# A change to a kernel

A Trainium2 kernel in Tile. Each change is traced through the code before it is run; then its result is given, and at the end why.

## The inputs

From the reference program:

~~~python
D_MODEL = 2048
BATCH = 1
SEQ = 256
DEPTH = 1
DEC_BATCH = 8
DEC_SEQ = 1
PAST_LEN = 2048
PAGE_SIZE = 128
HEAD_DIM = 64
ATT_WIDTH = D_MODEL // 2
N_Q_HEADS = ATT_WIDTH // HEAD_DIM
N_KV_HEADS = 4
GQA_GROUP = N_Q_HEADS // N_KV_HEADS
KV_WIDTH = N_KV_HEADS * HEAD_DIM
RWKV_WIDTH = D_MODEL - ATT_WIDTH
RWKV_HEADS = RWKV_WIDTH // HEAD_DIM
WINDOW = 128
BLOCK = 128
N_BUCKETS = 32
MAX_DISTANCE = 128
DECAY_LORA = 64
AAA_LORA = 64
GATE_LORA = 128
D_FF = 5504
ATT_COLS = ATT_WIDTH + 2 * KV_WIDTH
SHIFT_COLS = 3 * RWKV_WIDTH + DECAY_LORA + AAA_LORA + GATE_LORA
IN_COLS = ATT_COLS + SHIFT_COLS
RMS_EPS = 1e-5
GN_EPS = 64e-5
FFN_RES = 0.5
kernel_name = "hymba_swa_sink_rwkv7_macaron_step"
~~~

The reference program's inputs, by name, type and shape:

~~~text
x_prompt: float32 [1, 256, 2048]
x_sample: float32 [8, 1, 2048]
cache_k: float32 [1, 8, 128, 4, 64]
cache_v: float32 [1, 8, 128, 4, 64]
state_wkv: float32 [1, 8, 16, 64, 64]
state_shift: float32 [1, 8, 3328]
rel_bias: float32 [32, 16]
ffn1_norm: float32 [1, 2048]
ffn1_w_gate: float32 [1, 2048, 5504]
ffn1_w_up: float32 [1, 2048, 5504]
ffn1_w_down: float32 [1, 5504, 2048]
mix_norm: float32 [1, 2048]
w_in: float32 [1, 2048, 4864]
attn_sinks: float32 [1, 16]
shift_mu: float32 [1, 3328]
decay_w0: float32 [1, 1024]
decay_w2: float32 [1, 64, 1024]
aaa_a0: float32 [1, 1024]
aaa_a2: float32 [1, 64, 1024]
gate_g2: float32 [1, 128, 1024]
key_k: float32 [1, 1024]
key_a: float32 [1, 1024]
bonus_r_k: float32 [1, 16, 64]
ln_x_w: float32 [1, 1024]
ln_x_b: float32 [1, 1024]
w_out: float32 [1, 2048, 2048]
ffn2_norm: float32 [1, 2048]
ffn2_w_gate: float32 [1, 2048, 5504]
ffn2_w_up: float32 [1, 2048, 5504]
ffn2_w_down: float32 [1, 5504, 2048]
final_norm: float32 [2048]
~~~

## The kernel

This version passes the check below. Parts that the changes do not touch are left out, as marked.

~~~python
import math
from contextlib import ExitStack, nullcontext
import numpy as np
import concourse.bass as bass
import concourse.tile as tile
from concourse import mybir
F32 = mybir.dt.float32
F32R = mybir.dt.float32r
AF = mybir.ActivationFunctionType
ALU = mybir.AluOpType
AX = mybir.AxisListType
P = 128
NP = 256
NB = 8
T = NP + NB
D = 2048
KD = 16
FF = 5504
NF = 43
NPAIR = 8
NSH = 26
NIN = 38
HALF = (slice(0, 64), slice(64, 128))
PARTS = [8, 7, 7, 7, 7, 7]
BATCH = [2, 2, 2, 2]
CH, NRAW, NHL = 4, 6, 4
NACC, NM = 3, 5
NH, NQ, NT, NLD = 16, 8, 16, 6
ROW = 320
NWARM = 11
NGM, NKR, NUV, NTT, NBT = 10, 5, 3, 2, 5
NSTEP = 4
DWAIT = (11, 11, 11, 3)
PW = (2, 1, 3, 2, 9)
LAG = (8, 7, 7, 7)
ALPHA = math.exp(-0.5)
LKV = 26
SHARE = 14
SEQ = [('b', 0), ('b', 1), ('b', 2), ('b', 3), ('kv', 0), ('kv', 1), ('kv', 2), ('kv', 3), ('q', 0), ('q', 1), ('q', 2), ('q', 3), ('q', 4), ('q', 5), ('q', 6), ('q', 7)]
PASS = [[0,1,2,3],[4,5,6,7],[8,9,10,11,12,13,14,15]]
VG1, VGM, VG2, VGF = 0, 16, 32, 48
VMU, VKK, VKA, VA0, VRK, VLW, VLB, VSK, VSD = 64, 90, 98, 106, 114, 122, 130, 138, 154
NVEC = 155
CID, CBO, CCM, CMK = 0, 128, 256, 384
def body(tc, I, O):
    nc = tc.nc
    V, A, G, TE, SP = nc.vector, nc.scalar, nc.gpsimd, nc.tensor, nc.sync
    cnt = [0]
    big = [None]
    def uid(s):
        cnt[0] += 1
        return f"{s}{cnt[0]}"
    def tt(e, out, a, b, op):
        return e.tensor_tensor(out=out, in0=a, in1=b, op=op)
    def stt(out, a, s, b, op0, op1):
        return V.scalar_tensor_tensor(out=out, in0=a, scalar=s, in1=b, op0=op0, op1=op1)
    def ts(e, out, a, s1, op0, s2=None, op1=None):
        k = {} if op1 is None else dict(op1=op1)
        e.tensor_scalar(out=out, in0=a, scalar1=s1, scalar2=s2, op0=op0, **k)
    def act(out, in_, f, **k):
        return A.activation(out=out, in_=in_, func=f, **k)
    def bc(ap, shape):
        return ap.broadcast_to(list(shape))
    def mm(out, lhsT, rhs, start=True, stop=True, **k):
        return TE.matmul(out, lhsT, rhs, start=start, stop=stop, **k)
    def behind(i):
        tc.add_manual_dep(i.ins, big[0].ins.name, mybir.DependencyInfo(mybir.DependencyClass.NoSync, mybir.DependencyReason.SCHED_ONLY))
        return i
    tasks = []
    def tick(hold=()):
        for g in list(tasks):
            if g not in hold and next(g, tasks) is tasks:
                tasks.remove(g)
    def drain(only, hold=()):
        while any(g in only for g in tasks):
            tick(hold)
    def spawn(g):
        tasks.append(g)
        return g
    def pause(n):
        for _ in range(n):
            yield
    with ExitStack() as ctx:
        cp = ctx.enter_context(tc.tile_pool(name="cp", bufs=1))
        sp = ctx.enter_context(tc.tile_pool(name="sp", bufs=1))
        wp = ctx.enter_context(tc.tile_pool(name="wp", bufs=1))
        pp = ctx.enter_context(tc.tile_pool(name="pp", bufs=1, space=bass.MemoryType.PSUM))
        dp = ctx.enter_context(tc.tile_pool(name="dp", bufs=1, space=bass.MemoryType.DRAM))
        cur = [None]
        def blk(tag, n, dt=F32):
            t = sp.tile([P, n * ROW + (16 if tag == "y" else 0)], dt, tag=tag, bufs=1, name=uid(tag))
            return [t[:, j * ROW:j * ROW + T] for j in range(n)]
        def pairs(*rows):
            return [(t[j], t[j - 1]) for t in rows for j in range(len(t) - 1, 0, -2)]
        def tmp(shape=(P, T), dt=F32):
            pool, n = cur[0]
            return pool.tile(list(shape), dt, tag="t", bufs=n, name=uid("t"))
        def acc():
            return pp.tile([P, 512], F32, tag="acc", bufs=NACC, name=uid("acc"))
        def mp():
            return pp.tile([P, 512], F32, tag="m", bufs=NM, name=uid("m"))
        def chunk(src, n, e, ahead=True):
            w = n * P
            with tc.high_priority() if ahead else nullcontext():
                raw = wp.tile([P, CH * P], F32, tag="raw", bufs=NRAW, name=uid("raw"))
                hi = wp.tile([P, CH * P], F32R, tag="hi", bufs=NHL, name=uid("hi"))
                lo = wp.tile([P, CH * P], F32R, tag="lo", bufs=NHL, name=uid("lo"))
                SP.dma_start(raw[:, :w], src)
                A.copy(hi[:, :w], raw[:, :w])
                tt(e, lo[:, :w], raw[:, :w], hi[:, :w].bitcast(F32), ALU.subtract)
            return hi, lo
        def gemm(ps, src, xs, step=None, rng=None, ahead=True, ready=None, share=False):
            n = len(xs)
            for k0 in range(0, n, CH):
                k1 = min(n, k0 + CH)
                if rng and k0 not in rng:
                    continue
                hi, lo = ready or chunk(src[:, k0 * P:k1 * P], k1 - k0, G if share and k0 // CH % 2 else V, ahead)
                for k in range(k0, k1):
                    xh, xl = xs[k]
                    c = slice((k - k0) * P, (k - k0 + 1) * P)
                    mm(ps[:, :T], hi[:, c], xh, k == 0, False)
                    mm(ps[:, :T], hi[:, c], xl, False, False)
                    big[0] = mm(ps[:, :T], lo[:, c], xh, False, k == n - 1)
                if step:
                    step()
        vec = cp.tile([P, NVEC], F32, name="vec")
        C = cp.tile([P, 512], F32, name="C")
        ss = cp.tile([P, NSH, NB], F32, name="ss")
        ones = cp.tile([P, P], F32, name="ones")
        G.memset(ones, 1.0)
        eps = cp.tile([P, 2], F32, name="eps")
        G.memset(eps[:, 0:1], 1e-5)
        G.memset(eps[:, 1:2], 64e-5)
        act(eps[:, 0:1], eps[:, 0:1], AF.Copy)
        warm = mp()
        for _ in range(NWARM):
            mm(warm[:, :P], ones, ones)
        def vc(i):
            return vec[:, i:i + 1]
        class Norm:
            def __init__(self, col, to=None, sq=None, most=2, gains=None):
                self.gains = vec[:, col:col + KD] if gains is None else gains
                self.most, self.xs, self.sums = most, [], [[], []]
                self.to, self.sq, self.free = to, sq, []
            def split(self, x, pin=False):
                k = len(self.xs)
                g = self.gains[:, k:k + 1]
                hi, lo = self.to[k]
                keep = tc.keep_in_program_order if pin else lambda i: i
                ins = keep(act(hi, x, AF.Copy, scale=g))
                keep(stt(lo, x, g, hi.bitcast(F32), ALU.mult, ALU.subtract))
                self.xs.append((hi, lo))
                return ins
            def square(self, x, e=0, pin=False):
                if not (self.sums[0] or self.sums[1] or self.free):
                    self.free = list(self.sq)
                sq = self.free.pop(0)
                keep = tc.keep_in_program_order if pin else lambda i: i
                if e:
                    keep(tt(V, sq, x, x, ALU.mult))
                else:
                    keep(act(sq, x, AF.Square))
                self.sums[e].append(sq)
                if len(self.sums[e]) == self.most:
                    a, b, *c = self.sums[e]
                    keep(tt((G, V)[e], b, b, a, ALU.add))
                    self.sums[e] = [b, *c]
                    self.free.append(a)
            def rstd(self, r):
                ps = mp()
                p = self.sums[0] + self.sums[1]
                for i, q in enumerate(p):
                    mm(ps[:, :T], ones, q, i == 0, i == len(p) - 1)
                act(r, ps[:, :T], AF.Sqrt, scale=1.0 / D, bias=eps[:, 0:1])
                V.reciprocal(r, r)
                return r
        def early(pi):
            keep = tc.keep_in_program_order
            if pi == 1:
                keep(A.dma_start(vec, I["vec"]))
                keep(A.dma_start(C, I["cst"]))
                keep(A.dma_start(ss, I["shs"]))
        copies = [(n, c, b) for n, c in (("ks", "ck"), ("vs", "cv")) for b in range(NB)]
        def copy_one():
            n, c, b = copies.pop()
            tc.keep_in_program_order(A.dma_start(O[n][b, 0:127, :], I[c][b, 1:128, :]))
        def hblock(nf):
            h = cur[0][0].tile([P, max(PARTS), 2, ROW], F32R, tag="h", bufs=2, name=uid("h"))
            return [(h[:, k, 1, :T], h[:, k, 0, :T]) for k in reversed(range(nf))]
        def ffn(nrm, xr, gu, dn, nxt, load, begin=None, side=None, ready=None):
            rstd = None
            f0 = 0
            for pi, nf in enumerate(PARTS):
# ... lines 195 to 219 left out
                for f in range(f0 + n0 if first else f0, f0 + nf):
                    pgu = [acc(), acc()]
                    if first and f == n0:
                        sq = iter(range(KD))
                        def step():
                            for k in [x for _, x in zip(range(2), sq)]:
                                nrm.square(xr[k], k % 2, True)
# ... lines 227 to 241 left out
                    for j, pg, pu in now:
                        E = V if last else G
# ... lines 244 to 262 left out
        def first_ffn(n2):
            def load(k0):
                return n1.split(xr[k0], True)
            def nxt(o):
                n2.split(xr[o])
                n2.square(xr[o])
                A.dma_start(xsp[o], xr[o])
            with tc.tile_pool(name="f1", bufs=1) as fp:
                cur[0] = (fp, NH)
                x0 = fp.tile([P, KD + T], F32, name="x0")
# ... lines 273 to 278 left out
                for e, j0, j1 in ((A, 1, 2), (SP, 2, 4)):
                    xg = fp.tile([P, j1 - j0, T], F32, name=uid("x"))
                    e.dma_start(xg, I["xT"][:, j0:j1, :])
                    xr += [xg[:, j] for j in range(j1 - j0)]
                def more(q):
                    xg = fp.tile([P, 4, T], F32, tag="x", bufs=3, name=uid("x"))
                    tc.keep_in_program_order(A.dma_start(xg, I["xT"][:, q * 4:q * 4 + 4, :]))
                    xr.extend(xg[:, j] for j in range(4))
                ffn(n1, xr, I["gu1"], I["dn1"], nxt, load, more, None, first)
        def dec_state(fp, XR):
# ... lines 289 to 291 left out
            def bj(i):
                return bc(XR[:, i:i + 1, :], shp)
            for k in range(64 // n):
                r = slice(k * n, k * n + n)
                S, t1, t2 = (fp.tile(list(shp), F32, tag="sd", bufs=9, name=uid("sd")) for _ in range(3))
# ... lines 297 to 299 left out
                keep(tt(V, S, S, bj(1), ALU.mult))
                keep(tt(V, t2, bc(XR[:, 0, r].unsqueeze(2), shp), bj(2), ALU.mult))
                keep(tt(V, S, S, t2, ALU.subtract))
                keep(tt(V, S, S, t1, ALU.add))
                yield
                SP.dma_start(O["wkvs"][:, r, :], S)
        def mixing(n2, n3, XD, XR):
            with tc.tile_pool(name="mx", bufs=1) as mx:
                cur[0] = (mx, NT)
                return mixing_body(mx, n2, n3, XD, XR)
        def mixing_body(mx, n2, n3, XD, XR):
            def fix(shape, name):
                return mx.tile(list(shape), F32, name=name)
            def ring(shape, tag, bufs):
                return mx.tile(list(shape), F32, tag=tag, bufs=bufs, name=uid(tag))
            def load(src, shape):
                t = ring(shape, "ld", NLD)
                SP.dma_start(t, src)
                return t
            ident, bo, cm = C[:, CID:CID + P], C[:, CBO:CBO + P], C[:, CCM:CCM + P]
            msk = C[:, CMK:CMK + P]
            keep = fix((P, NP), "keep")
            G.memset(keep, 1.0)
            G.memset(keep.rearrange("p (c t) -> p c t", c=4)[:, :, 0:1], 0.0)
            shc = fix((P, NSH, NB + 1), "shc")
            wc = fix((P, NPAIR, 4), "wc")
            tw = fix((65, T), "tw")
            G.memset(tw[64:65, :], 1.0)
            rs = fix((P, T), "rs")
            PJ = [fix((P, 268), f"pj{i}") for i in range(3)]
# ... lines 330 to 337 left out
            less = fix((P, 8), "less")
            ts(V, less, half[:, 0:8], -1.0, ALU.mult, 1.0, ALU.add)
            mu = vec[:, VMU:VMU + NSH]
            ts(V, nmu, mu, -1.0, ALU.mult, 1.0, ALU.add)
            tt(V, ss, ss, bc(mu.unsqueeze(2), (P, NSH, NB)), ALU.mult)
            qd = fix((P, 2, NB, 4), "qd")
            nbat = len(BATCH)
            scr = [dp.tile([BATCH[b] * 16, 1024], F32, tag=f"sa{b}", name=f"sa{b}") for b in range(nbat)]
            mixed = [None] * 16
            have = [False]
            def win(t):
                ps = acc()
                gemm(ps, I["win"][t], n2.xs, tick, share=t >= SHARE)
                if not have[0]:
                    n2.rstd(rs)
                    have[0] = True
                return ps
            def shifted(t, d):
                ps = win(t)
                pj = PJ[t % 3]
                with tc.high_priority():
                    tt(V, pj[:, 1:1 + T], ps[:, :T], rs, ALU.mult)
                G.tensor_copy(shc[:, t, :], pj[:, NP:NP + NB + 1])
                act(d[:, :NP], pj[:, 0:NP], AF.Copy, scale=vc(VMU + t))
                A.copy(d[:, NP:], ss[:, t, :])
                stt(d, pj[:, 1:1 + T], nmu[:, t:t + 1], d, ALU.mult, ALU.add)
                return d
            la, sgl = fix((P, T), "la"), fix((P, T), "sgl")
            class Batch:
                pass
            def c4(x):
                return x[:, :NP].rearrange("p (c t) -> p c t", c=4)
            def prep(p, bt, k, xrr, xk, xv):
                lw = load(I["lw"][p], (P, 256))
                zp = mp()
                mm(zp[:, :T], lw[0:65, 0:P], tw[0:65, :])
                ap = mp()
                mm(ap[:, :T], lw[:, P:2 * P], la)
                sg, a = tmp(), tmp()
                act(sg, zp[:, :T], AF.Tanh, scale=0.5)
                ts(G, sg, sg, 0.5, ALU.mult, 0.5, ALU.add)
                act(a, ap[:, :T], AF.Tanh, scale=0.5, bias=half[:, 8 + p:9 + p])
                kk, b = tmp(), tmp()
                act(kk, xk, AF.Copy, scale=vc(VKK + p))
                act(b, kk, AF.Square)
                yield from pause(PW[0])
                nps = mp()
                mm(nps[:, :T], bo, b)
                V.reciprocal(b, nps[:, :T])
                W, Wi = tmp((P, 4, 65)), tmp((P, 4, 64))
                V.tensor_tensor_scan(Wi.rearrange("p c t -> p (c t)"), keep, sg[:, :NP], 0.0, ALU.mult, ALU.add)
                G.memset(W[:, :, 0:1], 1.0)
                act(W[:, :, 1:65], Wi, AF.Exp, scale=-ALPHA)
                act(Wi, Wi, AF.Exp, scale=ALPHA)
                tc.keep_in_program_order(act(XD[:, 1, p, :], sg[:, NP:T], AF.Exp, scale=-ALPHA))
                G.tensor_copy(wc[:, p, :], W[:, :, 64])
                yield from pause(PW[1])
                rk = tmp((P, T + 2 * NB))
                stt(b, b, 1e24, kk, ALU.min, ALU.mult)
                stt(b, a, 1.0, b, ALU.add, ALU.mult)
                act(a, a, AF.Identity, scale=half[:, p:p + 1], bias=less[:, p:p + 1])
                kx = a
                tt(V, kx, a, xk, ALU.mult)
                stt(rk[:, :T], xrr, vc(VRK + p), kx, ALU.mult, ALU.mult)
                yield
                BK, KR = ring((P, 4, 3, 64), "bk", 2), ring((P, 3, 4, 64), "kr", NKR)
# ... lines 404 to 406 left out
                s4 = (P, 4, 2, 64)
                tt(V, BK[:, :, 0:3:2, :], bc(c4(b).unsqueeze(2), s4), bc(Wi.unsqueeze(2), s4), ALU.mult)
                tt(V, BK[:, :, 1, :], c4(kx), Wi, ALU.mult)
                ts(G, XD[:, 6, p, :], kk[:, NP:T], 0.5, ALU.mult)
                for i, src in ((2, b), (3, xv), (4, kx), (5, xrr)):
                    G.tensor_copy(XD[:, i, p, :], src[:, NP:T])
                dq = rk[:, T:].rearrange("p (s b) -> p s b", s=2)
                tt(G, XD[:, 7, p, :], XD[:, 1, p, :], XD[:, 5, p, :], ALU.mult)
                tt(G, dq, XD[:, 2:5:2, p, :], bc(XD[:, 5:6, p, :], (P, 2, NB)), ALU.mult)
                vp = mp()
                for tb in range(2):
# ... lines 418 to 461 left out
                BT = ring((P, 4, P), "BT", NBT)
# ... lines 463 to 483 left out
            def newbatch(i):
                bt = Batch()
                n = BATCH[i]
                bt.i, bt.n, bt.left, bt.p0, bt.near = i, n, n, sum(BATCH[:i]), 0
                bt.KR, bt.bv = [None] * n, [None] * n
                bt.Gm = [[None, None] for _ in range(n)]
                bt.BT = [None] * n
                bt.UV = ring((P, 4, n, P), "uv", NUV)
                return bt
            def chain(bt):
# ... lines 494 to 499 left out
                X = ring((ng * nr, 32, 32), "X", 1)
                Y = ring((ng * nr, nj, 32), "Xt", 1)
                SP.dma_start(X.rearrange("p s t -> p (s t)"), bc(scr[bt.i].unsqueeze(1), (nr, ng, 1024)))
                for g in range(ng):
                    SP.dma_start(Y.rearrange("(r g) j t -> g r j t", g=ng)[g],
                                 scr[bt.i].rearrange("r (j g t) -> g r j t", g=ng, t=32)[g])
                TT = ring((P, n * 4, 64), "TT", NTT)
                for h in range(2):
                    G.memset(TT[h * 64 + 32:h * 64 + 64, :, 0:32], 0.0)
                yield from pause(DWAIT[bt.i])
                for s in range(1, 31):
                    m, w = -(-s // ng), 31 - s
                    t = ring((ng * nr, m, w), "st", 2)
                    shp = (ng * nr, m, w)
                    keep = behind if s == 1 else lambda i: i
                    keep(tt(V, t, bc(X[:, s:s + 1, s + 1:], shp), bc(Y[:, :m, s:s + 1], shp), ALU.mult))
                    tt(V, Y[:, :m, s + 1:], Y[:, :m, s + 1:], t, ALU.add)
                    if s % NSTEP == 0:
                        yield
                YT = X[:, 0:nj, :]
                V.transpose(YT, Y)
                W, PT = ring((P, n, 3, 64), "W", 1), ring((P, n, 3, 64), "PT", 1)
                TN = PT.rearrange("p k c t -> p (k c t)")[:, :n * 128].rearrange("p (m t) -> p m t", t=32)
                tt(V, TN.rearrange("p m (j g) -> p m j g", g=ng), YT.rearrange("p j (m g) -> p m j g", g=ng),
                   bc(unit.rearrange("p (j g) -> p j g", g=ng).unsqueeze(1), (P, n * 4, nj, ng)), ALU.add)
                V.transpose(TT[:, :, 32:64], TN)
                for h in range(2):
                    x = h * 64
                    V.transpose(TT[x:x + 32, :, 0:32], TN[x:x + 32])
                yield from pause(LAG[bt.i])
                ps = mp()
                for k in range(n):
# ... lines 532 to 537 left out
                for h in range(2):
                    r = slice(h * 64 + 32, h * 64 + 64)
                    A.copy(zs[r], ps[r, :n * P].rearrange("p (c t) -> p c t", t=32))
                yield
                ps = mp()
                for j in range(4 * n):
                    for h in range(2):
                        r = slice(h * 64 + 32, h * 64 + 64)
                        mm(ps[h * 64:h * 64 + 32, j * 32:j * 32 + 32], zs[r, j, :], TT[r, j, 32:64])
                for h in range(2):
                    r = slice(h * 64, h * 64 + 32)
                    A.copy(TT[r, :, 32:64], ps[r, :n * P].rearrange("p (c t) -> p c t", t=32))
                yield from pause(2)
                Ys = [yb[bt.p0 + k] for k in range(n)]
                uv = bt.UV
                N = ring((P, n, 4, 64), "N", 1)
                ub, wb = mp(), mp()
                for k in range(n):
                    for c in range(4):
                        x = (k * 4 + c) * 64
                        for h in range(2):
                            r, o = HALF[h], HALF[1 - h]
                            mm(ub[o, x:x + 64], TT[r, k * 4 + c, :], bt.KR[k][r, 2, c, :])
                            if c:
                                mm(wb[r, x:x + 64], TT[r, k * 4 + c, :], bt.KR[k][r, 0, c, :])
                v = wb[:, :n * 256].rearrange("p (k c t) -> p k c t", k=n, c=4)
                A.copy(W, v[:, :, 1:4, :])
                v = ub[:, :n * 256].rearrange("p (k c t) -> p c k t", k=n, c=4)
                for h in range(2):
                    (V.tensor_copy, A.copy)[h](uv[HALF[h], :, :, HALF[h]], v[HALF[1 - h]])
                yield from pause(2)
                pb, gb = mp(), mp()
                for k in range(n):
                    for c in range(1, 4):
                        x = (k * 3 + c - 1) * 64
                        for h in range(2):
                            r, o = HALF[h], HALF[1 - h]
                            mm(pb[o, x:x + 64], W[r, k, c - 1, :], bt.BT[k][r, c, r])
                            mm(gb[r, x:x + 64], W[r, k, c - 1, :], bt.Gm[k][h][r, c, 64:128])
                v = pb[:, :n * 192].rearrange("p (k c t) -> p k c t", k=n, c=3)
                for h in range(2):
                    A.copy(PT[HALF[h]], v[HALF[1 - h]])
                v = gb[:, :n * 192].rearrange("p (k c t) -> p k c t", k=n, c=3)
                for k in range(n):
                    tt(V, bt.KR[k][:, 1, 1:4, :], v[:, k], bt.KR[k][:, 1, 1:4, :], ALU.add)
                pN, pY = mp(), mp()
                for k in range(n):
                    for c in range(4):
                        x = (k * 4 + c) * 64
                        for h in range(2):
                            r = HALF[h]
                            mm(pN[r, x:x + 64], bt.BT[k][:, c, r], uv[:, c, k, r])
                for k in range(n):
                    for c in range(4):
                        x = (k * 4 + c) * 64
                        for h in range(2):
                            mm(pY[HALF[1 - h], x:x + 64], uv[:, c, k, HALF[h]], bt.Gm[k][h][:, c, 64:128],
                               k + c == 0, c == 0, skip_group_check=True)
                tt(V, N, pN[:, :n * 256].rearrange("p (k c t) -> p k c t", k=n, c=4),
                   bc(wc[:, bt.p0:bt.p0 + n, :].unsqueeze(3), (P, n, 4, 64)), ALU.mult)
                yield
                S = N[:, :, 0, :]
                for c in range(1, 4):
                    ps = mp()
                    for k in range(n):
                        x = (k * 4 + c) * 64
                        for h in range(2):
                            r, o = HALF[h], HALF[1 - h]
                            mm(ps[r, k * 64:k * 64 + 64], PT[r, k, c - 1, :], S[r, k])
                            mm(pY[o, x:x + 64], S[r, k], bt.KR[k][r, 1, c, :], False, True, skip_group_check=True)
                    Z, Sn = ring((P, n, 64), "Z", 2), ring((P, n, 64), "S", 3)
                    for k in range(n):
                        stt(Z[:, k], S[:, k], wc[:, bt.p0 + k, c:c + 1], N[:, k, c, :], ALU.mult, ALU.add)
                    for k in range(n):
                        stt(Sn[:, k], ps[:, k * 64:k * 64 + 64], wc[:, bt.p0 + k, c:c + 1], Z[:, k], ALU.mult, ALU.add)
                    S = Sn
                    yield
                for k in range(n):
                    for h in range(2):
                        (A.copy, V.tensor_copy)[h](Ys[k][HALF[h], :NP], pY[HALF[1 - h], k * NP:(k + 1) * NP])
                    A.copy(Ys[k][:, NP:T], XD[:, 7, bt.p0 + k, :])
                for k in range(n):
                    A.dma_start(O["wkvp"][bt.p0 + k], S[:, k])
                g2s = [load(I["g2"][bt.p0 + k], (P, P)) for k in range(n)]
                gps = []
                gs = [gnorm(Ys[k]) for k in range(n)]
                for _ in range(PW[3] + 1):
                    for g in gs:
                        next(g)
                    yield
                for k in range(n):
                    p, o = bt.p0 + k, Ys[k]
                    gp = mp()
                    mm(gp[:, :T], g2s[k], sgl)
                    stt(o, o, vc(VLW + p), bt.bv[k], ALU.mult, ALU.add)
                    stt(o, o, vc(VLB + p), gp[:, :T], ALU.add, ALU.mult)
                    mixed[p] = o
                if len(bts) == nbat and bt is bts[-1]:
                    spawn(turned())
                yield
            def turned():
                yield from pause(3)
                ps, xt = mp(), mp()
                for i in range(5):
                    TE.transpose((ps, xt)[i > 3][0:64, i % 4 * P:i % 4 * P + P], XD[:, i, :, :], ident)
                yield
                for h in range(2):
                    A.copy(XR[HALF[h], 0:4], ps[0:64].rearrange("p (c t) -> p c t", c=4)[:, :, HALF[h]])
                    A.copy(XR[HALF[h], 4], xt[0:64, HALF[h]])
                yield
            def gnorm(y):
                yp = mp()
                mm(yp[:, :T], cm, y)
                r = tmp()
                act(r, yp[:, :T], AF.Square)
                yield from pause(PW[3])
                vp = mp()
                mm(vp[:, :T], bo, r)
                act(r, vp[:, :T], AF.Sqrt, scale=1.0 / 64, bias=eps[:, 1:2])
                V.reciprocal(r, r)
                tt(V, y, yp[:, :T], r, ALU.mult)
                yield
            kT, Vt = [None] * 2, [None] * 2
            dkv = fix((P, 2, 2, NB), "dkv")
            kvn = [None] * 2
            def kvtask(w, p, xs):
                for h in range(2):
                    r = HALF[h]
                    A.dma_start(O[("kp", "vp")[w]][p, r], xs[h % len(xs)][r, P:NP])
                    G.tensor_copy(dkv[r, w, p, :], xs[h % len(xs)][r, NP:T])
                yield
                x = xs[0]
                tp = mp()
                TE.transpose(tp[0:8, 256:384], dkv[:, w, p, :], ident)
                if w:
                    for tb in range(2):
                        TE.transpose(tp[:, tb * P:(tb + 1) * P], x[:, tb * P:(tb + 1) * P], ident)
                    Vt[p] = kvb[4 + p][:, :256].rearrange("p (c t) -> p c t", c=2)
                    A.copy(Vt[p], tp[:, :256].rearrange("p (c t) -> p c t", c=2))
                if p == 0:
                    kvn[w] = tmp((8, 256))
                A.copy(kvn[w][:, p * P:(p + 1) * P], tp[0:8, 256:384])
                if p:
                    A.dma_start(O[("ks", "vs")[w]][:, 127, :], kvn[w])
            def softmax(s, mxv, sinks, n):
                nm, sm, es = (ring((P, 4), "st" + x, 6) for x in "abc")
                ts(V, nm[:, :n], mxv[:, :n], -1.0, ALU.mult)
                for j in range(n):
                    act(s[j], s[j], AF.Exp, bias=nm[:, j:j + 1], accum_out=sm[:, j:j + 1])
                w = n // len(sinks)
                for h, x in enumerate(sinks):
                    act(es[:, h * w:(h + 1) * w], nm[:, h * w:(h + 1) * w], AF.Exp, bias=x)
                tt(V, sm[:, :n], sm[:, :n], es[:, :n], ALU.add)
                V.reciprocal(sm[:, :n], sm[:, :n])
                for j in range(n):
                    if j < 2:
                        ts(V, s[j], s[j], sm[:, j:j + 1], ALU.mult)
                    else:
                        act(s[j], s[j], AF.Copy, scale=sm[:, j:j + 1])
            def attend(t, q):
                p = t // 4
                G.tensor_copy(qd[:, p, :, t % 4], q[:, NP:T])
                bs = [load(I["bias"][(2 * p + h) * 4 + t % 4], (P, 256)) for h in range(2)]
                yield
                spp = [mp(), mp()]
                for h in range(2):
                    mm(spp[h][:, 0:256], q[:, P:NP], kT[p][h][:, 0:NP])
                    mm(spp[h][:, 256:384], q[:, 0:P], kT[p][h][:, 0:P])
                sc = [(tmp((P, 256)), tmp((P, P))) for h in range(2)]
                mxv = ring((P, 4), "mxv", 6)
                for h, sps in enumerate(spp):
                    s1, s0 = sc[h]
                    head = (2 * p + h) * 4 + t % 4
                    for s, a, b, j in ((s1, sps[:, 0:256], bs[h], 0), (s0, sps[:, 256:384], bs[h][:, P:256], 1)):
                        V.tensor_tensor_reduce(out=s, in0=a, in1=b, op0=ALU.add, op1=ALU.max, scale=1.0,
                                               scalar=vc(VSK + head), accum_out=mxv[:, 2 * h + j:2 * h + j + 1])
                softmax([x for y in sc for x in y], mxv, [vc(VSK + (2 * p + h) * 4 + t % 4) for h in range(2)], 4)
                yield
                yield from pause(PW[4])
                for s1, s0 in sc:
                    tp = mp()
                    TE.transpose(tp[:, 0:P], s0, ident)
                    TE.transpose(tp[:, P:2 * P], s1[:, 0:P], ident)
                    TE.transpose(tp[:, 2 * P:3 * P], s1[:, P:256], ident)
                    A.copy(s1, tp[:, 0:256])
                    V.tensor_copy(s0, tp[:, 256:384])
                yield
                pt = sc
                op = mp()
                for h in range(2):
                    mm(op[:, h * 256:h * 256 + 256], Vt[p][:, 0, :], pt[h][0], True, False)
                    mm(op[:, h * 256 + P:h * 256 + 256], Vt[p][:, 1, :], pt[h][1], False, True)
                for h in range(2):
                    A.copy(q[HALF[h], :NP], op[HALF[h], h * 256:h * 256 + 256])
                mixed[8 + t] = q
# ... lines 733 to 735 left out
            def dec_scores(p):
                yield
                qb = qbs[p]
                G.memset(qb, 0.0)
                for h in range(2):
                    r = HALF[h]
                    G.tensor_copy(qb[r, :, h, :], qd[r, p])
                yield
                sps = mp()
                sv = sps[:, :64].rearrange("p (h x) -> p h x", h=2)
                for b in range(0, NB, 2):
                    kc = load(I["kc"][p, b // 2], (P, 2, P))
                    for j in range(2):
                        mm(sv[:, :, (b + j) * 4:(b + j) * 4 + 4], kc[:, j, :], qb[:, b + j])
                    if b % 4 == 2:
                        yield
                A.copy(sd.rearrange("p (h x) -> p h x", h=2)[:, :, p * 32:p * 32 + 32], sv)
            def dec_attend(att, scores):
# ... lines 754 to 767 left out
                mxv = ring((P, 4), "mxv", 6)
                V.tensor_tensor_reduce(out=s, in0=s2[:, 0:129], in1=bd, op0=ALU.add, op1=ALU.max, scale=1.0,
                                       scalar=vc(VSD), accum_out=mxv[:, 0:1])
                softmax([s], mxv, [vc(VSD)], 1)
# ... lines 772 to 776 left out
                pt = sd
                A.copy(pt, tp[:, 0:P])
                pn = mp()
                mm(pn[:, 0:P], ones, dg)
                od = qbs[1].rearrange("p b h i -> p (b h i)").rearrange("p (a b i) -> p a b i", a=2, i=4)
                for p in range(2):
                    for h in range(2):
                        r = HALF[h]
                        x = h * 64 + p * 32
                        tt(V, od[r, p], pn[r, x:x + 32].rearrange("p (b i) -> p b i", i=4),
                           bc(dkv[r, 1, p, :].unsqueeze(2), (64, NB, 4)), ALU.mult)
                yield
                op = mp()
# ... lines 790 to 798 left out
                for h in range(2):
                    r = HALF[h]
                    tt(V, of[r], ov[r, h, :], of[r], ALU.add)
                odv[0] = od
            shifted(0, la)
            act(tw[0:64, :], la[0:64, :], AF.Tanh)
            shifted(1, sgl)
            act(sgl, sgl, AF.Tanh, scale=0.5)
            ts(G, sgl, sgl, 0.5, ALU.mult, 0.5, ALU.add)
            bat, att, bts, scores = [], [], [], []
            for kind, i in SEQ:
                if kind == "b":
                    bt = newbatch(i)
                    for k in range(BATCH[i]):
                        p = bt.p0 + k
                        x = [shifted(2 + 3 * p + j, tmp()) for j in range(3)]
                        spawn(prep(p, bt, k, *x))
                    bat.append(spawn(chain(bt)))
                    bts.append(bt)
                    if len(bat) == len(BATCH):
                        A.dma_start(O["sh"], shc)
                elif kind == "kv":
                    w, p = i // 2, i % 2
                    ps = win(LKV + i)
                    if w:
                        xs = (tmp(),)
                        with tc.high_priority():
                            tt(V, xs[0], ps[:, :T], rs, ALU.mult)
                    else:
                        xs = (kvb[2 * p], kvb[2 * p + 1])
                        kT[p] = xs
                        for h in range(2):
                            G.memset(xs[h][HALF[1 - h], :], 0.0)
                            with tc.high_priority():
                                tt(V, xs[h][HALF[h], :], ps[HALF[h], :T], rs[HALF[h], :], ALU.mult)
                    spawn(kvtask(w, p, xs))
                else:
                    ps = win(LKV + 4 + i)
                    q = ob[i]
                    with tc.high_priority():
                        stt(q, ps[:, :T], 0.125, rs, ALU.mult, ALU.mult)
                    att.append(spawn(attend(i, q)))
                    if i % 4 == 3:
                        scores.append(spawn(dec_scores(i // 4)))
                    if len(att) == 8:
                        att.append(spawn(dec_attend(list(att), scores)))
            n2.xs = None
            xr = blk("x1", 8) + blk("x0", 8)
            for o in range(KD):
                SP.dma_start(xr[o], xsp[o])
            def split(i, to):
                hi, lo = to
                n = T if i < 8 else NP
                A.copy(hi[:, :n], mixed[i][:, :n])
                tt((G, V)[i % 2], lo[:, :n], mixed[i][:, :n], hi[:, :n].bitcast(F32), ALU.subtract)
                mixed[i] = (hi, lo)
            def need(ks):
                return [g for i, g in enumerate(bat) if any(k // 2 == i for k in ks)] + (att[:8] if max(ks) > 7 else [])
            k0 = 0
            late = []
            n3.to = pairs(blk("y", 8, F32R))
            for pi, ks in enumerate(PASS):
                drain(need(ks))
                if ks[0] > 7:
                    late.append(blk("kv", 6, F32R))
                to = pairs(*(late + xs4[:2] if ks[0] > 7 else xs4[pi:pi + 1]))
                with tc.high_priority():
                    for k, t in zip(ks, to):
                        split(k, t)
                if ks[0] > 7:
                    drain(att)
                    with tc.high_priority():
                        for k in ks:
                            hi, lo = mixed[k]
                            src = odv[0][:, (k - 8) // 4, :, k % 4]
                            A.copy(hi[:, NP:], src)
                            tt((G, V)[k % 2], lo[:, NP:], src, hi[:, NP:].bitcast(F32), ALU.subtract)
                for o in range(KD):
                    ps = acc()
                    gemm(ps, I["wout"][o, :, k0 * P:(k0 + len(ks)) * P], [mixed[k] for k in ks], tick)
                    with tc.high_priority():
                        tt(V, xr[o], ps[:, :T], xr[o], ALU.add)
                    if pi == len(PASS) - 1 and o < CH:
                        n3.split(xr[o])
                for k in ks:
                    mixed[k] = None
                k0 += len(ks)
            drain(list(tasks))
            n3.to += pairs(blk("o", 8, F32R), *late, *xs4[:2])
            return xr
        def second_ffn(n3, xr, XR):
            fin = Norm(VGF, most=3)
            def load(k):
                if k >= CH:
                    n3.split(xr[k], True)
            with tc.tile_pool(name="f2", bufs=1) as fp:
                cur[0] = (fp, NH)
                ys = [fp.tile([P, 4, T], F32, tag="y", bufs=4, name=uid("y")) for _ in range(4)]
                rt = fp.tile([88, 48], F32, name="rt")
                sq = fp.tile([P, NQ, T], F32, name="sq")
                n3.sq = fin.sq = [sq[:, j] for j in range(NQ)]
                def nxt(o):
                    fin.square(xr[o])
                    if o == 0:
                        act(rt[:, 7:8], fin.sums[0][0][0:88, 0:1], AF.Sqrt)
                    act(ys[o // 4][:, o % 4], xr[o], AF.Copy, scale=vc(VGF + o))
                side = dec_state(fp, XR)
                ffn(n3, xr, I["gu2"], I["dn2"], nxt, load, None, side)
                assert next(side, side) is side
                p = fin.sums[0]
                sm, rp, hot = mp(), mp(), mp()
                for i, q in enumerate(p):
                    for j in range(3):
                        mm(sm[0:88, j:j + 1], q[:, j * 88:j * 88 + 88], ones[:, 0:1], i + j == 0, i == 1, skip_group_check=True)
                for _ in range(3):
                    mm(hot[:, :P], ones, p[1][:, :P])
                act(rt[:, 0:3], sm[0:88, 0:3], AF.Sqrt, scale=1.0 / D, bias=eps[0:88, 0:1])
                V.reciprocal(rt[:, 0:3], rt[:, 0:3])
                for j in range(3):
                    mm(rp[:, j * 88:j * 88 + 88], bc(rt[:, j:j + 1], (88, P)), C[0:88, CID:CID + 88])
                rb, again = tmp(), mp()
                for j in range(3):
                    mm(again[:, j * 88:j * 88 + 88], bc(rt[:, j:j + 1], (88, P)), C[0:88, CID:CID + 88])
                A.copy(rb, again[:, :T])
                for i, (e, o, n) in enumerate(((V, 0, 1), (V, 1, 1), (V, 2, 2), (V, 4, 4), (G, 8, 1), (V, 9, 2), (G, 11, 1), (V, 12, 3), (G, 15, 1))):
                    y = ys[o // 4][:, o % 4:o % 4 + n]
                    r = rb if e is G else rp[:, :T]
                    tt(e, y, y, bc(r.unsqueeze(1), (P, n, T)), ALU.mult)
                    (SP, A)[i % 2].dma_start(O["yT"][:, o:o + n, :], y)
        xsp = [dp.tile([P, T], F32, tag=f"xsp{o}", name=f"xsp{o}") for o in range(KD)]
        xs4 = [blk(f"x{i}", 8, F32R) for i in (3, 2, 1, 0)]
        kvb, ob, yb = blk("kv", 6), blk("o", 8), blk("y", 8)
        n2, n3 = Norm(VGM, pairs(*xs4), ob), Norm(VG2)
        first_ffn(n2)
        with tc.tile_pool(name="dx", bufs=1) as dx:
            XD = dx.tile([P, 8, NPAIR, NB], F32, name="XD")
            XR = dx.tile([P, 5, 64], F32, name="XR")
            second_ffn(n3, mixing(n2, n3, XD, XR), XR)
OUTS = dict(yT=(P, KD, T), kp=(2, P, P), vp=(2, P, P), ks=(NB, P, 256), vs=(NB, P, 256),
            wkvp=(NPAIR, P, 64), wkvs=(P, 64, 64), sh=(P, NSH, NB + 1))
def _sources():
    att, o = 1536, []
    t = lambda s: np.arange(s, s + P)
    o += [t(att + 3072), t(att + 3200)]
    for p in range(8):
        o += [t(att + j * 1024 + p * P) for j in range(3)]
    o += [t(1024), t(1152), t(1280), t(1408)]
    for q in range(8):
        o.append(_qcols(q))
    return np.concatenate(o)
def _qcols(t):
    p, i = t // 4, t % 4
    return np.concatenate([np.arange(h * 64, h * 64 + 64) for h in (8 * p + i, 8 * p + 4 + i)])
def _buckets():
    n = np.arange(0, 129)
    large = 16 + (np.log(np.maximum(n, 1) / 16.0) / math.log(8.0) * 16).astype(np.int64)
    return np.where(n < 16, n, np.minimum(large, 31))
# ... lines 956 to 1000 left out
def unlay(o):
    y = o["yT"].transpose(2, 1, 0).reshape(T, D)
    kv = lambda x: np.ascontiguousarray(x.reshape(2, 2, 64, P).transpose(3, 0, 1, 2)).reshape(1, 1, P, 4, 64)
    wp = o["wkvp"].reshape(16, 64, 64).transpose(0, 2, 1)[None, None]
    ws = o["wkvs"].reshape(2, 8, NB, 64, 64).transpose(2, 1, 0, 3, 4).reshape(1, NB, 16, 64, 64)
    sh = np.empty((9, NSH * P), np.float32)
    sh[:, _sources()[:NSH * P] - 1536] = o["sh"].transpose(2, 1, 0).reshape(9, NSH * P)
    c = np.ascontiguousarray
    return (c(y[None, :NP]), c(y[NP:, None]), kv(o["kp"]), kv(o["vp"]), c(wp), c(sh[None, None, 0]),
            c(o["ks"].reshape(1, NB, P, 4, 64)), c(o["vs"].reshape(1, NB, P, 4, 64)), c(ws), c(sh[None, 1:]))
def kernel(**inputs):
    import concourse.bacc as bacc
    from concourse.bass_utils import run_bass_kernel_spmd
    arrays = layout({k: np.asarray(v) for k, v in inputs.items()})
    nc = bacc.Bacc("TRN2", target_bir_lowering=False, num_devices=1, dynamic_dma_scratch_size=1024)
    I = {k: nc.dram_tensor("in_" + k, v.shape, mybir.dt.from_np(v.dtype), kind="ExternalInput").ap()
         for k, v in arrays.items()}
    O = {k: nc.dram_tensor("out_" + k, s, F32, kind="ExternalOutput").ap() for k, s in OUTS.items()}
    with tile.TileContext(nc, schedule_with_timeline_sim=True) as tc:
        body(tc, I, O)
    r = run_bass_kernel_spmd(nc, [{"in_" + k: v for k, v in arrays.items()}], core_ids=[0])
    return unlay({k: np.asarray(r.results[0]["out_" + k]) for k in OUTS})
~~~

## The check

Each version is built for the chip and then run in the instruction-level simulator with its race detector on. The run must end, and the outputs must be finite and agree with the reference within bounds. A version can fail by a data race, a semaphore race, a deadlock, NaN or inf, wrong values, a read of memory that it has not written, or a refusal by the build. The simulator fills memory that was never written with NaN and refuses most reads of bytes that still belong to an earlier tile. Tile gives a tile its slot at its first write; tiles of one tag take their slots in the order in which the code first writes them, while other ready work may be reordered; a deadlock over slots is found when the kernel is built.

## Change 1, to the kernel above

~~~diff
--- before.py
+++ after.py
@@ -29,15 +29,19 @@
 ROW = 320
 NWARM = 11
 NGM, NKR, NUV, NTT, NBT = 10, 5, 3, 2, 5
-NSTEP = 4
-DWAIT = (11, 11, 11, 3)
-PW = (2, 1, 3, 2, 9)
-LAG = (8, 7, 7, 7)
+LAG = (11, 7, 7, 7)
+P1 = 1
+P2 = 3
+TURN = 2
+SMALL = (1, 1, 1, 0)
+HOP = (2, 2)
+NSTEP = 5
+DWAIT = (11, 10, 11, 3)
+PW = (2, 1, 3, 3, 9)
 ALPHA = math.exp(-0.5)
 LKV = 26
-SHARE = 14
-SEQ = [('b', 0), ('b', 1), ('b', 2), ('b', 3), ('kv', 0), ('kv', 1), ('kv', 2), ('kv', 3), ('q', 0), ('q', 1), ('q', 2), ('q', 3), ('q', 4), ('q', 5), ('q', 6), ('q', 7)]
-PASS = [[0,1,2,3],[4,5,6,7],[8,9,10,11,12,13,14,15]]
+SEQ = [('b', 0), ('b', 1), ('b', 2), ('kv', 0), ('kv', 1), ('kv', 2), ('kv', 3), ('q', 0), ('q', 1), ('q', 2), ('q', 3), ('b', 3), ('q', 4), ('q', 5), ('q', 6), ('q', 7)]
+PASS = [[0, 1, 2, 3], [8, 9, 10, 11, 12, 13, 14, 15], [4, 5, 6, 7]]
 VG1, VGM, VG2, VGF = 0, 16, 32, 48
 VMU, VKK, VKA, VA0, VRK, VLW, VLB, VSK, VSD = 64, 90, 98, 106, 114, 122, 130, 138, 154
 NVEC = 155
@@ -109,13 +113,13 @@
                 A.copy(hi[:, :w], raw[:, :w])
                 tt(e, lo[:, :w], raw[:, :w], hi[:, :w].bitcast(F32), ALU.subtract)
             return hi, lo
-        def gemm(ps, src, xs, step=None, rng=None, ahead=True, ready=None, share=False):
+        def gemm(ps, src, xs, step=None, rng=None, ahead=True, ready=None):
             n = len(xs)
             for k0 in range(0, n, CH):
                 k1 = min(n, k0 + CH)
                 if rng and k0 not in rng:
                     continue
-                hi, lo = ready or chunk(src[:, k0 * P:k1 * P], k1 - k0, G if share and k0 // CH % 2 else V, ahead)
+                hi, lo = ready or chunk(src[:, k0 * P:k1 * P], k1 - k0, V, ahead)
                 for k in range(k0, k1):
                     xh, xl = xs[k]
                     c = slice((k - k0) * P, (k - k0 + 1) * P)
@@ -347,7 +351,7 @@
             have = [False]
             def win(t):
                 ps = acc()
-                gemm(ps, I["win"][t], n2.xs, tick, share=t >= SHARE)
+                gemm(ps, I["win"][t], n2.xs, tick)
                 if not have[0]:
                     n2.rstd(rs)
                     have[0] = True
@@ -365,6 +369,18 @@
             la, sgl = fix((P, T), "la"), fix((P, T), "sgl")
             class Batch:
                 pass
+            def sums(sq):
+                sm = mp()
+                for j in range(3):
+                    mm(sm[0:88, j * 2:j * 2 + 2], sq[:, j:T:3], bo[:, 0:P:64])
+                return sm[0:88, 0:6].rearrange("p (j h) -> p h j", h=2)
+            def spread(s, to):
+                d = dp.tile([2, T], F32, tag=uid("dr"), name=uid("dr"))
+                SP.dma_start(d.rearrange("h (p j) -> p h j", j=3), s)
+                yield from pause(HOP[0])
+                for h in range(2):
+                    behind(SP.dma_start(to[HALF[h]], bc(d[h:h + 1], (64, T))))
+                yield from pause(HOP[1])
             def c4(x):
                 return x[:, :NP].rearrange("p (c t) -> p c t", c=4)
             def prep(p, bt, k, xrr, xk, xv):
@@ -547,7 +563,7 @@
                 for h in range(2):
                     r = slice(h * 64, h * 64 + 32)
                     A.copy(TT[r, :, 32:64], ps[r, :n * P].rearrange("p (c t) -> p c t", t=32))
-                yield from pause(2)
+                yield from pause(P1)
                 Ys = [yb[bt.p0 + k] for k in range(n)]
                 uv = bt.UV
                 N = ring((P, n, 4, 64), "N", 1)
@@ -564,8 +580,8 @@
                 A.copy(W, v[:, :, 1:4, :])
                 v = ub[:, :n * 256].rearrange("p (k c t) -> p c k t", k=n, c=4)
                 for h in range(2):
-                    (V.tensor_copy, A.copy)[h](uv[HALF[h], :, :, HALF[h]], v[HALF[1 - h]])
-                yield from pause(2)
+                    (A.copy, V.tensor_copy)[h](uv[HALF[h], :, :, HALF[h]], v[HALF[1 - h]])
+                yield from pause(P2)
                 pb, gb = mp(), mp()
                 for k in range(n):
                     for c in range(1, 4):
@@ -620,8 +636,8 @@
                     A.dma_start(O["wkvp"][bt.p0 + k], S[:, k])
                 g2s = [load(I["g2"][bt.p0 + k], (P, P)) for k in range(n)]
                 gps = []
-                gs = [gnorm(Ys[k]) for k in range(n)]
-                for _ in range(PW[3] + 1):
+                gs = [gnorm(Ys[k], SMALL[bt.i]) for k in range(n)]
+                for _ in range(PW[3] + 1 + SMALL[bt.i] * sum(HOP)):
                     for g in gs:
                         next(g)
                     yield
@@ -636,7 +652,7 @@
                     spawn(turned())
                 yield
             def turned():
-                yield from pause(3)
+                yield from pause(TURN)
                 ps, xt = mp(), mp()
                 for i in range(5):
                     TE.transpose((ps, xt)[i > 3][0:64, i % 4 * P:i % 4 * P + P], XD[:, i, :, :], ident)
@@ -645,11 +661,21 @@
                     A.copy(XR[HALF[h], 0:4], ps[0:64].rearrange("p (c t) -> p c t", c=4)[:, :, HALF[h]])
                     A.copy(XR[HALF[h], 4], xt[0:64, HALF[h]])
                 yield
-            def gnorm(y):
+            def gnorm(y, small):
                 yp = mp()
                 mm(yp[:, :T], cm, y)
                 r = tmp()
                 act(r, yp[:, :T], AF.Square)
+                if small:
+                    A.copy(y, yp[:, :T])
+                    yield from pause(PW[3])
+                    s = ring((88, 2, 3), "s", 4)
+                    act(s, sums(r), AF.Sqrt, scale=1.0 / 64, bias=eps[0:88, 1:2])
+                    V.reciprocal(s, s)
+                    yield from spread(s, r)
+                    tt(V, y, y, r, ALU.mult)
+                    yield
+                    return
                 yield from pause(PW[3])
                 vp = mp()
                 mm(vp[:, :T], bo, r)
@@ -815,8 +841,6 @@
                         spawn(prep(p, bt, k, *x))
                     bat.append(spawn(chain(bt)))
                     bts.append(bt)
-                    if len(bat) == len(BATCH):
-                        A.dma_start(O["sh"], shc)
                 elif kind == "kv":
                     w, p = i // 2, i % 2
                     ps = win(LKV + i)
@@ -838,6 +862,8 @@
                     with tc.high_priority():
                         stt(q, ps[:, :T], 0.125, rs, ALU.mult, ALU.mult)
                     att.append(spawn(attend(i, q)))
+                    if i == 1:
+                        behind(A.dma_start(O["sh"], shc))
                     if i % 4 == 3:
                         scores.append(spawn(dec_scores(i // 4)))
                     if len(att) == 8:
@@ -856,12 +882,13 @@
                 return [g for i, g in enumerate(bat) if any(k // 2 == i for k in ks)] + (att[:8] if max(ks) > 7 else [])
             k0 = 0
             late = []
+            more = blk("e", 2, F32R)
             n3.to = pairs(blk("y", 8, F32R))
             for pi, ks in enumerate(PASS):
                 drain(need(ks))
                 if ks[0] > 7:
                     late.append(blk("kv", 6, F32R))
-                to = pairs(*(late + xs4[:2] if ks[0] > 7 else xs4[pi:pi + 1]))
+                to = pairs(*(late + [xs4[1], more] if ks[0] > 7 else xs4[:1]))
                 with tc.high_priority():
                     for k, t in zip(ks, to):
                         split(k, t)
@@ -884,7 +911,7 @@
                     mixed[k] = None
                 k0 += len(ks)
             drain(list(tasks))
-            n3.to += pairs(blk("o", 8, F32R), *late, *xs4[:2])
+            n3.to += pairs(blk("o", 8, F32R), *late, xs4[1], more)
             return xr
         def second_ffn(n3, xr, XR):
             fin = Norm(VGF, most=3)
~~~

### Trace

1. The diff, hunk by hunk.
- Constants: `LAG`, `P1`, `P2`, `TURN`, `SMALL`, `HOP`, `NSTEP`, `DWAIT`, `PW` change pauses. `SEQ` moves `('b', 3)` to after `('q', 3)`. `PASS` puts entries 8..15 of `mixed` second. `SHARE` goes.
- `gemm`, `win`: the `share` argument goes; every `lo` subtraction is on Vector.
- `sums`, `spread`: new, with one `m` PSUM tile and a DRAM tile of its own tag per call.
- `chain`: pauses become `P1` and `P2`; the engines of the `uv` copies swap; the `gnorm` loop lengthens.
- `turned`: pause `TURN`.
- `gnorm`: a `small` branch with ring `s`, 4 buffers of (88, 2, 3).
- `SEQ` loop: `A.dma_start(O["sh"], shc)` leaves the `b` branch and enters the `q` branch under `if i == 1`.
- Passes: new block `more` under tag `e`; destinations become `xs4[:1]` or `late + [xs4[1], more]`; the tail of `n3.to` changes accordingly.

2. `share` removal. The only caller passing it was `win`. `chunk(..., V, ahead)` runs the same subtraction on an SBUF pair on Vector, a legal engine for it. No remaining printed line names `SHARE`. Closed.

3. `sums`. With T = 264, `sq[:, j:T:3]` has 88 columns for j = 0, 1, 2, and `bo[:, 0:P:64]` has 2, so each matmul gives 88 x 2 in columns `j*2:j*2+2`. The last trip writes columns 4 and 5. Each matmul is a complete single-instruction group on disjoint columns; the Trainium skill's PSUM page says a first matmul clears only bits, not data, so columns 0..3 keep their values. `act` reads columns 0..5, all written. Closed.

4. `spread`. Does the round trip put the right value at each token? `s[p, h, j]` is token 3p + j of head h, and `d.rearrange("h (p j) -> p h j", j=3)` stores it at `d[h, 3p + j]`. The reload spreads `d[h:h+1]` over 64 partitions of `r`. Both halves of `r` are rewritten after `sums(r)` has read it; Tile tracks that WAR and the DRAM RAW through `d`. DMA touches only SBUF and DRAM. `behind` adds a scheduling edge to an earlier matmul, so it points backward. Closed by tracked tiles.

5. `gnorm` trip counts. Small: `pause(3)`, then HOP 2 + 2, then one yield, which is 8. The loop is `PW[3] + 1 + SMALL*4` = 3 + 1 + 4 = 8. Batch 3: 3 + 1 = 4 against 4. No `next` runs past the end, and `tt(V, y, y, r, ALU.mult)` is emitted before the eighth yield. `y` is evacuated by `A.copy(y, yp[:, :T])` before it is multiplied. Closed.

6. The `uv` swap. Source is PSUM with shifted halves, destination SBUF. ScalarE and VectorE both may read PSUM, so exchanging them is legal. Both halves are still written before `pN` and `pY` read `uv`.

7. Pass destinations. Pass 0 entries 0..3: `xs4[:1]` is one 8-column block, 4 pairs. Pass 1 entries 8..15: `late` gives 3 pairs, `xs4[1]` 4, `more` 1, total 8. Pass 2 entries 4..7 rewrite `xs4[0]`, whose pass 0 readers are tracked. Tags `x1` and `x0` belong to `xs4[2]` and `xs4[3]`, which is what `xr` takes over; no overlap with `xs4[0:2]`. `n3.to`: y 4, o 4, kv 3, x2 4, more 1 = 16. Tag `y` is first rewritten at pi = 2 after the split of entries 4..7, so all of `yb` has been consumed by then. Closed.

8. Are the columns of `wout` still in step? `k0` is 0, 4, 12, so pass 1 takes columns 4..11 for entries 8..15. Whether `layout` permutes by `PASS` is left out; this stays open and carries no verdict.

9. `need` and `turned`. Pass 1: `k // 2` is 4..7, matching no batch, so only `att[:8]` drains. Pass 2: batches 2 and 3. `turned` is spawned only when `len(bts) == nbat`, so batch 2 ending early does not trigger it; batch 3 does, and `drain(list(tasks))` runs it out. `XR` is complete before `second_ffn`. Closed.

10. `tmp` slots, NT = 16. A small `gnorm` now holds `r` across four more ticks, two per batch. Its release needs `sums`, the two DMAs and one multiply, none of which writes another `t` tile first. A cycle is not shown by the printed lines; `prep` is partly left out.

11. The moved output DMA. Which tiles of `shc` exist at that point? The writer is in `shifted`: `G.tensor_copy(shc[:, t, :], pj[:, NP:NP + NB + 1])`. The calls are `shifted(0, la)`, `shifted(1, sgl)` and, per batch, `shifted(2 + 3 * p + j, tmp())`.
- b0: p = 0, 1 gives t = 2..7.
- b1: p = 2, 3 gives t = 8..13.
- b2: p = 4, 5 gives t = 14..19.
- b3: p = 6, 7 gives t = 20..25.
New `SEQ` order: b0, b1, b2, kv0..kv3, q0, q1, q2, q3, b3, q4..q7. `if i == 1` sits in the `else` branch, so i is the q index and fires at q1, three entries before b3.

12. Could i = 1 be met elsewhere, or a later DMA fill in? `('b', 1)` and `('kv', 1)` take other branches. `O["sh"]` has only this one printed store, and the old one under `len(bat) == len(BATCH)` is deleted. In the old order that test fired at b3, with all 26 tiles written; so the old store was complete and the new one is not.

13. Does scheduling rescue it? Tile's dependencies follow program order: the DMA read of `shc` is traced after 20 tile writes, so the six b3 writes become WAR successors and must wait for the DMA. `behind` only orders it after an earlier matmul. On every schedule the DMA reads `shc[:, 20:26, :]` before anything in the mixing phase has written it.

14. What do those bytes hold? `shc` has its slot from the write of t = 0, but columns 20..25 (6 x 9 x 4 = 216 bytes per partition) have no printed writer before. The `mx` pool opens after `f1` closes, so the bytes either were never written (NaN) or still belong to a first-FFN tile, which the simulator refuses. Lines 330 to 337 are left out; the printed line after `fix((P, NSH, NB + 1), "shc")` holds no memset, and a fill there would still leave wrong shift states for heads 12..15.

15. Weighing. The read of six unwritten `shc` tiles is certain on every schedule. The open points on `wout` order and `t` slots are only possible. The forecast is a read of memory that is not yet written or holds an earlier tile's data, with NaN or wrong `sh` values as the alternative faces of the same fault.

Verdict before the run: it reads memory that it has not written, or goes out of bounds (chance of passing: 3 in 100).

### Result

The version read memory that it had not written, or went out of bounds.

~~~text
RuntimeError: Attempt to read data for sbuf tensor shc_10401 (id: 1779) accessed memory that's potentially conflicting with
  - h1317_7018 (line 193, 
~~~

## Trying a fix

Steps 11 to 14 found this fault: `shc_10401` is the tile `shc`, and `h1317_7018` is the earlier first-FFN `h` tile whose bytes remain; the message is cut there. The store must follow `('b', 3)`; testing q5 keeps it deferred in the `q` branch.

~~~diff
--- before.py
+++ after.py
@@ -863,5 +863,5 @@
                         stt(q, ps[:, :T], 0.125, rs, ALU.mult, ALU.mult)
                     att.append(spawn(attend(i, q)))
-                    if i == 1:
+                    if i == 5:
                         behind(A.dma_start(O["sh"], shc))
                     if i % 4 == 3:
~~~

At q5 all four `b` entries have been traced, so all 26 copies into `shc` precede the store and Tile makes it wait for them. No tile, slot or byte is added. The remaining risk is a fault hidden by the first one: the left-out `layout` must permute `wout` by `PASS`, or the values come out wrong. The failing version got through the build, which speaks against a slot deadlock. Chance of passing: 87 in 100.

The patched version passed the check.

The run confirms that the store of `shc` is complete at q5, and `wout` order held in the simulator and slots in the build; the patched version was not run on a chip. The patch cures the fault and keeps the moved store, giving up only its place at q1 for one four `q` entries later. Directly after `('b', 3)` in the `b` branch would do too. That `layout` permutes `wout` rested on left-out lines.

## Why change 1 failed

The rule is that Tile takes dependencies from the order of the code: a read waits for writers traced before it, and a writer traced later waits for the read. It follows from Tile's tracking of accesses; `behind` adds only an edge from an earlier matmul. The kernel before the change was protected by `if len(bat) == len(BATCH)`, true only after the last batch's `shifted` calls. A chip would be harmed as well (not run): stale bytes would reach `O["sh"]` for t = 20..25.

The trace in hindsight. Steps 11 to 13 decided it, and they hold. Step 10 miscounts the ticks: since `PW[3]` also rose from 2 to 3, a small `gnorm` holds `r` five ticks longer than before the change; four is the difference from the other branch of the new code. Its "two DMAs" are the two reloads into `r`; the store of `s` to DRAM, for which the reloads wait, comes before them.

Step 14 allowed two states for the bytes; the message settles it for an earlier tile's data. Step 2's "only caller" rests partly on `ffn`, partly left out, and step 14 on lines 330 to 337. Step 8 (`layout` and the `wout` order) and step 10 (`prep` and the `t` slots) stayed open. The patched version keeps both unchanged: its pass settles the `wout` order in the simulator, and the build settles the slots.

To carry over. When a change reorders a loop that fills a tile piece by piece and also moves the store of the whole tile, list which pieces have been written, in code order, at the store's new place; Tile will not wait for a writer that the code issues later.
